# A change to a kernel

A Trainium2 kernel in raw Bass. Each change is traced through the code before it is run; then its result is given, and at the end why.

## The inputs

From the reference program:

~~~python
D_MODEL = 1024
BATCH = 1
SEQ = 256
DEPTH = 1
D_MIX = D_MODEL
D_CONV = D_MIX // 2
CONV_GROUPS = 8
D_GLA = D_MIX - D_CONV
GLA_HEADS = 4
HEAD_V = D_GLA // GLA_HEADS
HEAD_K = HEAD_V // 2
D_GLA_K = GLA_HEADS * HEAD_K
GATE_RANK = 16
GATE_NORMALIZER = 16.0
CHUNK = 64
D_FF = 2816
CONV_WIDTH = 3
EPS = 1e-6
SPLIT_SIZES = (D_CONV, D_CONV, D_CONV,
               D_GLA_K, D_GLA_K, D_GLA, D_GLA,
               GATE_RANK, GATE_RANK)
D_IN = sum(SPLIT_SIZES)
DEPTH_2 = 2
HEAD_DIM = 64
N_HEADS_TOTAL = D_MODEL // HEAD_DIM
N_HEADS_FOX = N_HEADS_TOTAL // 2
N_HEADS_SB = N_HEADS_TOTAL - N_HEADS_FOX
N_HEADS_SWA = N_HEADS_TOTAL
N_KV_SWA = max(1, N_HEADS_SWA // 8)
WINDOW = 128
Q_BLOCK = 128
ROPE_THETA = 500000.0
ROPE_DIM = HEAD_DIM // 4
D_FF_2 = ((8 * D_MODEL // 3 + 127) // 128) * 128
N_EXPERTS = 8
TOP_K = 2
D_FF_EXPERT = 7 * D_MODEL // 2
D_PLE = 256
LN_EPS = 1e-5
N_EVEN = (DEPTH_2 + 1) // 2
N_ODD = DEPTH_2 // 2
DEEPNORM_ALPHA = (2.0 * DEPTH_2) ** 0.25
def setup_inputs(seed=0):
    out = dict(first_inputs(seed))
    for name, value in second_inputs(seed + 1).items():
        if name != "x":
            out[name + "_2"] = value
    return out
def setup_inputs(seed=0):
    import zlib
    import numpy as np
    out = dict(_drawn_inputs(seed))
    spreads = {}
    factors = {'gate_bias_fwd': 3.655, 'gate_bias_bwd': 3.135, 'c_sinks_2': 7.821, 'router_b_2': 6.476}
    for name, (base, spread) in spreads.items():
        noise = np.random.default_rng([zlib.crc32(name.encode()), seed]).standard_normal(out[name].shape)
        drawn = base * np.exp(spread * noise) if base else spread * noise
        out[name] = jnp.asarray(drawn.astype(out[name].dtype))
    for name, factor in factors.items():
        out[name] = (out[name] * factor).astype(out[name].dtype)
    return out
~~~

## The kernel

This version passes the check below. Parts that the changes do not touch are left out, as marked.

~~~python
from contextlib import ExitStack
import concourse.bass as bass
from concourse import mybir
ALU = mybir.AluOpType
ACT = mybir.ActivationFunctionType
# ... lines 6 to 11 stand in the diff
SEQ, D = 256, 1024
NT = SEQ // P
KD = D // P
NB = 512
RING = 4
CHUNK = 2048
D_HALF = 512
GLA_HEADS, HEAD_K, HEAD_V, GLA_CHUNK, RANK = 4, 64, 128, 64, 16
N_GK = GLA_HEADS * HEAD_K
C_GB, C_GC, C_GV, C_Q, C_K, C_V, C_GO, C_LR = 0, 512, 1024, 1536, 1792, 2048, 2560, 3072
D_IN = 3104
D_FF = 2816
KF = D_FF // P
KP = -(-D_FF // 512)
RMS_EPS, LN_EPS = 1e-6, 1e-5
DH = 64
N_AB = 8
FOX_W = N_AB * DH
AB_IN = 6 * FOX_W + N_AB
AB_QA, AB_KA, AB_VA, AB_FA = 0, FOX_W, 2 * FOX_W, 3 * FOX_W
AB_QS, AB_KS, AB_VS = 3 * FOX_W + N_AB, 4 * FOX_W + N_AB, 5 * FOX_W + N_AB
N_SWA, N_KV = 16, 2
SWA_IN = (N_SWA + 2 * N_KV) * DH
SWA_K, SWA_V = N_SWA * DH, (N_SWA + N_KV) * DH
ROPE_HALF = 8
N_EXP, D_EXP, D_PLE = 8, 3584, 256
KE = D_EXP // P
ITEMS = N_EXP + 3
ALPHA = 4.0 ** 0.25
SB_SETS = 3
SCW = 3 * P
NEG = -1.0e30
DECAY = 1.0 / 16.0
N_STREAM = ["w_lr", "w_in", "w_out", "w_up", "w_down", "ab_in", "ab_out", "ffn_up", "ffn_down", "ple0", "qkv", "c_out",
            "moe", "ple1"]
def weight_plan(w):
    def wide(m, k, n0, n):
        step = min(k, CHUNK // n) if n < NB else CHUNK // NB
        return (n0, n, [(k0, min(step, k - k0), m) for k0 in range(0, k, step)])
    def project(m, k, n):
        return [wide(m, k, n0, min(NB, n - n0)) for n0 in range(0, n, NB)]
    def gated(m):
        out = []
        for n0 in range(0, D_FF, NB):
            n = min(NB, D_FF - n0)
            out += [wide(m, KD, n0, n), wide(m, KD, D_FF + n0, n)]
        return out
    def ple(i):
        return [wide(w["ple_proj"][i], D_PLE // P, n0, NB) for n0 in range(0, D, NB)] + \
            [wide(w["ple_gate"][i], KD, n0, NB) for n0 in range(0, D, NB)]
    return [
        ("w_lr", [wide(w["w_in"], KD, C_LR, 2 * RANK)]),
        ("w_in", project(w["w_in"], KD, C_LR)), ("w_out", project(w["w_out"], KD, D)),
        ("w_up", gated(w["w_up"])), ("w_down", project(w["w_down"], KF, D)),
        ("ab_in", project(w["ab_in"], KD, AB_IN)), ("ab_out", project(w["ab_out"], KD, D)),
        ("ffn_up", gated(w["ffn_up"])), ("ffn_down", project(w["ffn_down"], KF, D)),
        ("ple0", ple(0)),
        ("qkv", project(w["qkv"], KD, SWA_IN)), ("c_out", project(w["c_out"], KD, D)),
        ("moe", []), ("ple1", ple(1)),
    ]
MOE_PAIRS = D_EXP // NB
MOE_DOWN = [4] * 6 + [2, 2]
MOE_UP_CHUNKS = MOE_PAIRS * 4
MOE_CHUNKS = MOE_UP_CHUNKS + 2 * len(MOE_DOWN)
def build(nc, a, out, upto="end"):
    weights = dict(
        w_in=a["w_in"][0], w_out=a["w_out"][0], w_up=a["w_up"][0], w_down=a["w_down"][0],
        ab_in=a["ab_w_in_2"][0], ab_out=a["ab_w_out_2"][0], ffn_up=a["ffn_w_gate_up_2"][0],
        ffn_down=a["ffn_w_down_2"][0], qkv=a["c_w_qkv_2"][0], c_out=a["c_w_out_2"][0],
        ple_gate=[a["ple_w_gate_2"][0], a["ple_w_gate_2"][1]],
        ple_proj=[a["ple_w_proj_2"][0], a["ple_w_proj_2"][1]],
    )
    moe_up, moe_down = a["moe_w_gate_up_2"][0], a["moe_w_down_2"][0]
    stop = len(N_STREAM) if upto == "end" else N_STREAM.index(upto) + 1
    plan = weight_plan(weights)[:stop]
    live = set(N_STREAM[:stop])
    phase, chunk0 = {}, {}
    c = b = 0
    for name, blocks in plan:
        phase[name], chunk0[name] = [], c
        for n0, n, pieces in blocks:
            phase[name].append((b, c, n0, n, pieces))
            b, c = b + 1, c + len(pieces)
    N_STATIC = c
    width = {cc + i: n * nk for bl in phase.values() for _, cc, _, n, ps in bl for i, (_, nk, _) in enumerate(ps)}
    LOOPS = {"w_in": (3, 2 * NB), "ab_in": (3, 2 * NB), "w_up": (5, NB), "ffn_up": (5, NB)}
    with ExitStack() as ctx:
        free = [-(-nc.sbuf_base // 64) * 64]
        TOP = 229344
        def nbytes(shape):
            n = 4
            for s in shape[1:]:
                n *= s
            return -(-n // 32) * 32
        def at(name, shape, dt, offset):
            assert offset + nbytes(shape) <= TOP, (name, offset + nbytes(shape), TOP)
            return nc.alloc_sbuf_tensor_at(name, shape, dt, offset=offset)
        def sb(name, shape, dt=F32):
            t = at(name, shape, dt, free[0])
            free[0] += nbytes(shape)
            return t
        def layout(first, *specs):
            made = []
            for name, shape, dt in specs:
                made.append(at(name, shape, dt, first))
                first += nbytes(shape)
            return made
        sems = {}
        def S(name):
            if name not in sems:
                sems[name] = ctx.enter_context(nc.semaphore(name))
            return sems[name]
        w_raw = sb("w_raw", [P, RING, CHUNK])
        w_hi = sb("w_hi", [P, RING, CHUNK], F32R)
        w_lo = sb("w_lo", [P, RING, CHUNK], F32R)
        x = sb("x", [P, NT, D])
# ... lines 128 to 135 stand in the diff
        tri_fwd = sb("tri_fwd", [P, P])
        tri_bwd = sb("tri_bwd", [P, P])
        slot_row = sb("slot_row", [P, P])
        head_gain = sb("head_gain", [P, HEAD_V])
        rb_row = sb("rb_row", [P, N_EXP])
        stat = sb("stat", [P, 16])
        bn = sb("bn", [P, NT, 2, 6])
        route = sb("route", [P, 256])
        route_u = sb("route_u", [P, NT, 8], U32)
        route_i = sb("route_i", [P, 4], I32)
        at_xt = free[0]
        at_phase = at_xt + 2 * nbytes([P, KD, SEQ])
        xt_hi, xt_lo = layout(at_xt, ("xt_hi", [P, KD, SEQ], F32R), ("xt_lo", [P, KD, SEQ], F32R))
        (junk,) = layout(at_xt, ("junk", [P, NT, D], F32))
        (p0, logd, tmp0, cum, e1, e2, e3, qk0, conv_w, gate_w, dec, ss8) = layout(
            at_phase, ("p0", [P, NT, D_IN], F32), ("logd", [P, NT, NB], F32), ("tmp0", [P, NT, NB], F32),
            ("cum", [P, 4, SEQ], F32), ("e1", [P, 4, SEQ], F32), ("e2", [P, 4, SEQ], F32),
            ("e3", [P, 4, SEQ], F32), ("qk0", [P, 4, SEQ], F32), ("conv_w", [P, 3, D_HALF], F32),
            ("gate_w", [2 * RANK + 1, 2 * N_GK], F32), ("dec", [P, 4, 4], F32), ("ss8", [P, 3, 8], F32))
        o_logd = at_phase + nbytes([P, NT, D_IN])
        (kout, st, lrt) = layout(
            o_logd, ("kout", [P, NT, NB], F32),
            ("st", [P, 2, 2, 2 * NT, P], F32),
            ("lrt", [2 * RANK + 1, SEQ], F32))
        (state, q_half) = layout(
            at_xt, ("state", [P, 4, 4, HEAD_V], F32), ("q_half", [P, 2, 4, SEQ], F32))
        (ht_hi, ht_lo, ug, uv, cw, cw_rows) = layout(
            at_phase, ("ht_hi", [P, KF, SEQ], F32R), ("ht_lo", [P, KF, SEQ], F32R), ("ug", [P, 4, SEQ], F32),
            ("uv", [P, 4, SEQ], F32), ("cw", [P, 3, 2 * KF], F32), ("cw_rows", [2 * KF, 3, P], F32))
        (p1, qk1, pt, stick, mask_fox, neg_head, ct, fbias, lf, cq, smx, mask_sb, keep_sb) = layout(
            at_phase, ("p1", [P, NT, AB_IN], F32), ("qk1", [P, 8, SEQ], F32), ("pt", [P, 2, SCW], F32),
            ("stick", [P, SB_SETS, 2, SCW], F32), ("mask_fox", [P, SCW], F32), ("neg_head", [P, N_AB, P], F32),
            ("ct", [P, SEQ], F32), ("fbias", [P, N_AB], F32), ("lf", [P, 3, NT, N_AB], F32),
            ("cq", [P, NT, N_AB], F32), ("smx", [P, 6, NT, N_AB], F32), ("mask_sb", [P, SCW], F32),
            ("keep_sb", [P, SCW], F32))
        (s_all,) = layout(at_xt, ("s_all", [P, N_AB, SCW], F32))
        (p2, qk2, pt2, mask_swa, kdup, rope, rtmp, smx2, sink, s_more) = layout(
            at_phase, ("p2", [P, NT, SWA_IN], F32), ("qk2", [P, 10, SEQ], F32), ("pt2", [P, 2, SCW], F32),
            ("mask_swa", [P, SCW], F32), ("kdup", [P, NT, N_KV, 2, DH], F32),
            ("rope", [P, 2, NT, ROPE_HALF], F32), ("rtmp", [P, 4, NT, 18 * ROPE_HALF], F32),
            ("smx2", [P, 2, 6, NT, 8], F32), ("sink", [P, N_SWA], F32), ("s_more", [P, N_AB, SCW], F32))
# ... lines 177 to 182 stand in the diff
            ("xg_lo", [P, KD, P], F32R), ("mh_hi", [P, KE, P], F32R), ("mh_lo", [P, KE, P], F32R),
            ("mg", [P, NB], F32), ("mh", [P, 2, NB], F32), ("rw", [P, KD, N_EXP], F32))
        (ys_hi, ys_lo, sel, selt, gslot) = layout(
            at_xt, ("ys_hi", [P, D], F32R), ("ys_lo", [P, D], F32R), ("sel", [P, NT, P], F32R),
            ("selt", [P, SEQ], F32R), ("gslot", [P, 1], F32))
        psum = ctx.enter_context(nc.psum_tensor("psum", [P, 8, NB], F32))
        acc = [[psum[:, 2 * s + t, :] for t in range(NT)] for s in range(2)]
        scr = psum[:, 4:8, :]
        def sb_bank(g, u):
            return psum[:, (4, 6, 0)[g % SB_SETS] + u, :]
        def sb_banks(g):
            b_ = (4, 6, 0)[g % SB_SETS]
            return psum[:, b_:b_ + 2, 0:SCW]
        def acc_t(s, c_):
            return psum[:, 2 * s + c_ // 2, (c_ % 2) * SEQ:(c_ % 2 + 1) * SEQ]
        def acc_tall(s, nc_):
            return psum[:, 2 * s:2 * s + -(-nc_ // 2), :].rearrange("p b (f n) -> p (b f) n", n=SEQ)
        N_BEFORE_MOE = chunk0.get("moe", N_STATIC)
        R_ITEM = MOE_CHUNKS // RING
        def item_width(k):
            down = MOE_UP_CHUNKS <= k < MOE_CHUNKS
            return NB * MOE_DOWN[(k - MOE_UP_CHUNKS) % len(MOE_DOWN)] if down else CHUNK
        block = ctx.enter_context(nc.Block())
        class Place:
            chunk, cap, looping = 0, N_BEFORE_MOE, False
        def split_loop(eng, name, body, me=None, unroll=False):
            bl = phase[name]
            if name in LOOPS and not unroll:
                trips, _ = LOOPS[name]
                with eng.Fori(0, trips) as i:
                    if me:
                        me.looping, before = True, me.chunk
                    body(bl[0:2], i)
                if me:
                    assert me.chunk == before + RING
                    me.looping, me.chunk = False, before + RING * trips
                bl = bl[2 * trips:]
            for i in range(0, len(bl), 2):
                body(bl[i:i + 2], 0)
        def ncol(name, n0, r):
            return n0 if isinstance(r, int) else r * LOOPS[name][1] + n0
        def sl(n0, n):
            return slice(n0, n0 + n) if isinstance(n0, int) else bass.ds(n0, n)
        def wait_used(eng, c, r=0):
            eng.wait_ge(S("w_used"), RING + c + RING * r)
        def wait_evacuated(eng, bb, r=0):
            eng.wait_ge(S(f"acc_free{bb % 2}"), bb // 2 + 2 + r)
        def last_block(name):
            return phase[name][-1][0]
        def wait_phase_evacuated(eng, name):
            wait_evacuated(eng, last_block(name))
            if len(phase[name]) > 1:
                wait_evacuated(eng, last_block(name) - 1)
        @block.sync
        def _(sp):
            for t in range(NT):
                sp.dma_start(x[:, t, :], a["x"][0, t * P:(t + 1) * P, :]).then_inc(S(f"x_landed{t}"), 16)
            def load(k, r, src, nk, n):
                sp.wait_ge(S("lo_ready"), k + 1 + RING * r)
                sp.dma_start(w_raw[:, k % RING, 0:nk * n].rearrange("p (k n) -> p k n", n=n), src)\
                  .then_inc(S(f"w_landed{k % RING}"), 16)
            def loads(name, r0=0):
                def body(blocks, r):
                    for _, cc, n0, n, ps in blocks:
                        for i, (k0, nk, m) in enumerate(ps):
                            load(cc + i, r + r0, m[k0 * P:(k0 + nk) * P, sl(ncol(name, n0, r), n)]
                                 .rearrange("(k p) n -> p k n", p=P), nk, n)
                split_loop(sp, name, body)
            for name in N_STREAM[:min(stop, N_STREAM.index("moe"))]:
                loads(name)
            if "moe" in live:
                def expert(e, r):
                    k = N_BEFORE_MOE
                    for j in range(MOE_PAIRS):
                        for n0 in (j * NB, D_EXP + j * NB):
                            for k0 in (0, 4):
                                load(k, r, moe_up[bass.ds(e, 1), k0 * P:(k0 + 4) * P, n0:n0 + NB]
                                     .rearrange("e (k p) n -> p (e k) n", p=P), 4, NB)
                                k += 1
                    for n0 in (0, NB):
                        k0 = 0
                        for nk in MOE_DOWN:
                            load(k, r, moe_down[bass.ds(e, 1), k0 * P:(k0 + nk) * P, n0:n0 + NB]
                                 .rearrange("e (k p) n -> p (e k) n", p=P), nk, NB)
                            k, k0 = k + 1, k0 + nk
                with sp.Fori(0, N_EXP) as i:
                    expert(i, i * R_ITEM)
                sp.wait_ge(S("routed"), 1)
                n_items = sp.value_load(route_i[0:1, 3:4], min_val=N_EXP, max_val=ITEMS)
                for j in range(ITEMS - N_EXP):
                    with sp.If(n_items > N_EXP + j):
                        e = sp.value_load(route_i[0:1, j:j + 1], min_val=0, max_val=N_EXP - 1)
                        expert(e, (N_EXP + j) * R_ITEM)
                    sp.end_ifs()
                if "ple1" in live:
                    loads("ple1", n_items * R_ITEM)
            for q in range(2):
                sp.wait_ge(S("ple_added"), 3 + q)
                sp.dma_start(out[0, :, q * NB:(q + 1) * NB].rearrange("(t p) n -> p t n", p=P), x[:, :, q * NB:(q + 1) * NB])\
                  .then_inc(S("out_landed"), 16)
            sp.wait_ge(S("out_landed"), 32)
        def kv_place(g, c_):
            order = [[(0, 0), (1, 0), (0, 2), (1, 2), (2, 2), (3, 2)], [(0, 1), (1, 1), (2, 3), (3, 3), (2, 1), (3, 1)]]
            i = order[c_ % 2].index((g, c_))
            return scr[:, 2 * (c_ % 2) + i // 4, (i % 4) * P:(i % 4 + 1) * P]
        gains = [("norm_mix_pre", 0), ("norm_mix_post", 0), ("norm_ffn_pre", 0), ("norm_ffn_post", 0),
                 ("ln_mix_g_2", 0), ("ln_mix_b_2", 0), ("ln_ffn_g_2", 0), ("ln_ffn_b_2", 0),
                 ("ln_mix_g_2", 1), ("ln_mix_b_2", 1), ("ln_ffn_g_2", 1), ("ln_ffn_b_2", 1)]
        @block.gpsimd
        def _(pool):
            def one(ins):
                pool.drain()
            def gain_row(i):
                if i >= 2:
                    pool.wait_ge(S("gain_used"), i - 1)
                g, l = gains[i]
                pool.dma_start(gain[:, i % 2, :], a[g][l:l + 1, :].broadcast_to([P, D]))\
                    .then_inc(S(f"gain_landed{i % 2}"), 16)
            def keep(t, pattern, first, per_row, fill=0.0, op=ALU.is_ge):
                one(pool.affine_select(out=t, in_=t, pattern=pattern, compare_op=op, fill=fill, base=first,
# ... lines 303 to 308 stand in the diff
                               base=0, channel_multiplier=1).then_inc(S("ident_ready"), 1)
            pool.dma_start(conv_w[:], a["conv_a"].broadcast_to([P, 3, D_HALF])).then_inc(S("conv_w_landed"), 16)
            pool.dma_start(head_gain[:], a["gla_head_norm"].broadcast_to([P, HEAD_V])).then_inc(S("head_gain_landed"), 16)
            pool.dma_start(rb_row[:], a["router_b_2"].broadcast_to([P, N_EXP])).then_inc(S("rb_landed"), 16)
            pool.memset(gate_w[:], 0.0)
            for t, v in ((ones, 1.0), (tri_incl, 1.0), (tri_excl, 1.0), (neg_from, -1.0), (neg_ones, -1.0),
                         (tri_fwd, DECAY), (tri_bwd, DECAY)):
                pool.memset(t[:], v)
            pool.iota(slot_row[:], pattern=[[1, P]], base=0, channel_multiplier=0,
                      allow_small_or_imprecise_dtypes=True)
            one(None)
            for src, r, cc in (("gate_up_fwd", 0, 0), ("gate_up_bwd", RANK, N_GK)):
                pool.dma_start(gate_w[r:r + RANK, cc:cc + N_GK], a[src][0]).then_inc(S("gate_w_landed"), 16)
            for src, cc in (("gate_bias_fwd", 0), ("gate_bias_bwd", N_GK)):
                pool.dma_start(gate_w[2 * RANK:2 * RANK + 1, cc:cc + N_GK], a[src]).then_inc(S("gate_w_landed"), 16)
            keep(tri_incl[:], [[1, P]], 0, -1)
            keep(tri_excl[:], [[1, P]], -1, -1)
            keep(neg_from[:], [[-1, P]], 0, 1)
            keep(tri_fwd[:], [[1, P]], 0, -1)
            keep(tri_bwd[:], [[-1, P]], 0, 1)
            keep(tri_fwd[:, GLA_CHUNK:P], [[0, P - GLA_CHUNK]], -GLA_CHUNK, 1)
            keep(tri_bwd[:, 0:GLA_CHUNK], [[0, GLA_CHUNK]], GLA_CHUNK - 1, -1)
            pool.drain().then_inc(S("tri_ready"), 1)
            for bb in (1, 2, 3):
                wait_evacuated(pool, bb)
            pool.wait_ge(S("conv_w_landed"), 16)
            gc, gv = p0[:, :, C_GC:C_GC + D_HALF], p0[:, :, C_GV:C_GV + D_HALF]
            ya = y[:, :, 0:D_HALF]
            one(pool.tensor_tensor(gc, gc, gv, ALU.mult))
            pool.memset(gv, 0.0)
            one(pool.memset(ya, 0.0))
            for dst, src in ((gv[1:P, :, :], gc[0:P - 1, :, :]), (gv[0:1, 1:2, :], gc[P - 1:P, 0:1, :]),
                             (ya[0:P - 1, :, :], gc[1:P, :, :]), (ya[P - 1:P, 0:1, :], gc[0:1, 1:2, :])):
                pool.dma_start(dst, src).then_inc(S("shift_landed"), 16)
            pool.wait_ge(S("shift_landed"), 64)
            for dst, tap in ((ya, 2), (gv, 0), (gc, 1)):
                for t in range(NT):
                    pool.tensor_tensor(dst[:, t, :], dst[:, t, :], conv_w[:, tap, :], ALU.mult)
            one(None)
            one(pool.tensor_tensor(gv, gv, gc, ALU.add))
            one(pool.tensor_tensor(ya, ya, gv, ALU.add))
            pool.tensor_tensor(ya, ya, p0[:, :, C_GB:C_GB + D_HALF], ALU.mult).then_inc(S("ya_ready"), 1)
            if "w_up" in live:
                pool.wait_ge(S("t_source"), 2 * NT)
                pool.dma_start(cw_rows[:], a["conv_ffn"][0].rearrange("j (k p) -> k j p", p=P)).then_inc(S("cw_landed"), 16)
                pool.dma_start(rw[:], a["router_w_2"][0].rearrange("(k p) e -> p k e", p=P)).then_inc(S("rw_landed"), 16)
                pool.dma_start(pn[:], a["p_2"][0, 0].rearrange("(t p) n -> p t n", p=P)).then_inc(S("p_landed"), 16)
            gain_row(2)
            if "w_up" in live:
                gain_row(3)
            if "ab_in" in live:
                for i in (4, 5):
                    gain_row(i)
                wait_phase_evacuated(pool, "w_down")
                pool.dma_start(fbias[:], a["ab_b_f_2"].broadcast_to([P, N_AB])).then_inc(S("fbias_landed"), 16)
                for t, v in ((mask_fox[:], 0.0), (mask_sb[:], 0.0), (keep_sb[:], 1.0), (neg_head[:], -1.0), (ct[:], 0.0)):
                    pool.memset(t, v)
                one(None)
                keep(mask_fox[:, 0:P], [[-1, P]], 0, 1, NEG)
                keep(mask_fox[:, P:SCW], [[-1, SEQ]], P, 1, NEG)
                for t, fill in ((mask_sb, NEG), (keep_sb, 0.0)):
                    keep(t[:, 0:SEQ], [[1, SEQ]], -1, -1, fill)
                    keep(t[:, SEQ:SCW], [[1, P]], -1, -1, fill)
                keep(neg_head[:], [[1, N_AB], [0, P]], 0, -1, 0.0)
                keep(neg_head[:], [[-1, N_AB], [0, P]], 0, 1, 0.0)
                pool.drain().then_inc(S("ab_masks_ready"), 1)
            if "ffn_up" in live:
                for i in (6, 7):
                    gain_row(i)
            if "qkv" in live:
                pool.wait_ge(S("p_t"), 1)
                pool.dma_start(pn[:], a["p_2"][1, 0].rearrange("(t p) n -> p t n", p=P)).then_inc(S("p_landed"), 16)
# ... lines 381 to 394 left out
        def _(act):
# ... lines 396 to 431 left out
            def squares(name):
                for bb, cc, n0, n, ps in phase[name]:
                    round_to(cc + len(ps) + 2)
                    wait_used(act, cc + len(ps))
                    for t in range(NT):
                        col = 8 + NT * (n0 // NB) + t
# ... lines 438 to 484 left out
            def up_conv(blocks, r):
                (bg, cg, n0, n, _), (bv, cv, _, _, _) = blocks
                j, nc_ = n0 // NB, n // P
# ... lines 488 to 556 left out
            def up_gated(blocks, r):
                (bg, cg, n0, n, _), (bv, cv, _, _, _) = blocks
                j, nc_ = n0 // NB, n // P
# ... lines 560 to 623 left out
            def item(i):
# ... lines 625 to 641 left out
                for n in range(2):
# ... lines 643 to 646 left out
                    copy(ys_hi[:, n * NB:(n + 1) * NB], psum[:, 4 + n, :], scale=gslot[:, 0:1])\
# ... lines 648 to 669 left out
        def _(dve):
# ... lines 671 to 706 left out
            def rms_after(n, i, name, done):
# ... lines 708 to 712 left out
                for t in range(NT):
                    for bb, _, n0, w_, _ in phase[name]:
# ... lines 715 to 721 left out
            def add_half(h, part):
                cols = slice(h * NB, (h + 1) * NB)
# ... lines 724 to 728 left out
            def follow_add(name):
                for bb, cc, n0, n, ps in phase[name]:
                    round_to(cc + len(ps) + 2)
                    wait_used(dve, cc + len(ps))
                    add_half(n0 // NB, lambda t: acc[bb % 2][t])
# ... lines 734 to 830 left out
            def up_conv(blocks, r):
                (bg, cg, n0, n, _), (bv, cv, _, _, _) = blocks
                j, nc_ = n0 // NB, n // P
# ... lines 834 to 949 left out
            def up_gated(blocks, r):
                (bg, cg, n0, n, _), (bv, cv, _, _, _) = blocks
                j, nc_ = n0 // NB, n // P
# ... lines 953 to 1031 left out
            def item(i):
# ... lines 1033 to 1048 left out
                for n in range(2):
# ... lines 1050 to 1053 left out
                    o = slice(n * NB, (n + 1) * NB)
# ... lines 1055 to 1076 left out
            if "moe" in live:
# ... lines 1078 to 1140 left out
                    TT(tmp8, pick, eid8, ALU.mult)
                    dve.drain()
                    dve.reduce_sum(eidf[:, k:k + 1], tmp8, AX_X)
                    for src, dst in ((rank1, sc), (comb, cc_)):
                        TT(hot1, src, pick.unsqueeze(1).broadcast_to([P, NT, N_EXP]), ALU.mult)
                        dve.drain()
                        dve.reduce_sum(dst[:, :, N_EXP + k], hot1, AX_X)
                        dve.drain()
                    TS(sc[:, :, N_EXP + k], sc[:, :, N_EXP + k], -1.0 - P, None, ALU.add)
                    dve.drain()
                dve.tensor_copy(route_i[:, 0:3], eidf[:, 0:3])
                dve.drain().then_inc(S("routed"), 1)
                n_items = dve.value_load(route_i[0:1, 3:4], min_val=N_EXP, max_val=ITEMS)
                with dve.Fori(0, ITEMS) as i:
                    with dve.If(i < n_items):
                        item(i)
                    dve.end_ifs()
                me.cap = N_STATIC
                for t in range(NT):
                    for h in range(2):
                        dve.bn_stats(bn[:, t, h, :], y[:, t, h * NB:(h + 1) * NB])
                layer_norm(7, 10, y)
            if "ple1" in live:
                r = n_items * R_ITEM
                me.chunk += RING
                ple(1, 10, r)
        @block.tensor
        def _(pe):
            pe.sem_inc(S("w_used"), RING)
            mm = pe.matmul
            def products(bl, r, hi, lo, r4=None, used=None):
                bb, cc, n0, n, ps = bl
                ra = 0 if r4 is not None else r
                rc = r if r4 is None else r4
                pe.wait_ge(S(f"acc_free{bb % 2}"), bb // 2 + 1 + ra)
                kmax = ps[-1][0] + ps[-1][1] - 1
                for i, (k0, nk, _) in enumerate(ps):
                    slot = (cc + i) % RING
                    pe.wait_ge(S("lo_ready"), RING + cc + i + 1 + RING * rc)
                    if used:
                        used(k0)
                    for kk in range(nk):
                        k = k0 + kk
                        wh = w_hi[:, slot, kk * n:(kk + 1) * n]
                        wl = w_lo[:, slot, kk * n:(kk + 1) * n]
                        for t in range(NT):
                            o = acc[bb % 2][t][:, 0:n]
                            mm(o, hi(k, t), wh, start=(k == 0), stop=False)
                            mm(o, hi(k, t), wl, start=False, stop=False)
                            m = mm(o, lo(k, t), wh, start=False, stop=(k == kmax))
                    m.then_inc(S("w_used"), 1)
            def products_t(bl, r):
                bb, cc, n0, n, ps = bl
                pe.wait_ge(S(f"acc_free{bb % 2}"), bb // 2 + 1 + r)
                for i, (k0, nk, _) in enumerate(ps):
                    slot = (cc + i) % RING
                    pe.wait_ge(S("lo_ready"), RING + cc + i + 1 + RING * r)
                    for kk in range(nk):
                        k = k0 + kk
                        for c_ in range(n // P):
                            cols = slice(kk * n + c_ * P, kk * n + (c_ + 1) * P)
                            o = acc_t(bb % 2, c_)
                            mm(o, w_hi[:, slot, cols], xt_hi[:, k, :], start=(k == 0 and c_ % 2 == 0), stop=False,
                               skip_group_check=True)
                            mm(o, w_hi[:, slot, cols], xt_lo[:, k, :], start=False, stop=False, skip_group_check=True)
                            m = mm(o, w_lo[:, slot, cols], xt_hi[:, k, :], start=False, stop=(k == KD - 1),
                                   skip_group_check=True)
                    m.then_inc(S("w_used"), 1)
            xh = lambda k, t: xt_hi[:, k, t * P:(t + 1) * P]
            xl = lambda k, t: xt_lo[:, k, t * P:(t + 1) * P]
            hh = lambda k, t: ht_hi[:, k, t * P:(t + 1) * P]
# ... lines 1212 to 1226 stand in the diff
            operand(0, y)
            project("w_lr", xh, xl)
            wait_phase_evacuated(pe, "w_lr")
            for t in range(NT):
                i = turn(scr[0:2 * RANK, 0, t * P:(t + 1) * P], p0[:, t, C_LR:C_LR + 2 * RANK])
            i.then_inc(S("lr_t"), 1)
            pe.wait_ge(S("lrt_ready"), 1)
            pe.wait_ge(S("lrt_ones"), 1)
            pe.wait_ge(S("gate_w_landed"), 64)
            for t in range(NT):
                i = mm(scr[:, 2 + t, :], lrt[:, t * P:(t + 1) * P], gate_w[:], start=True, stop=True)
            i.then_inc(S("gate_pre"), 1)
            project("w_in", xh, xl)
            wait_phase_evacuated(pe, "w_in")
            pe.wait_ge(S("logd_ready"), 1)
            pe.wait_ge(S("tri_ready"), 1)
            for g in range(4):
                for t in range(NT):
                    o = (g % 2) * SEQ + t * P
                    i = mm(psum[:, 2 + g // 2, o:o + P], logd[:, t, g * P:(g + 1) * P], (tri_fwd if g < 2 else tri_bwd)[:],
                           start=True, stop=True)
            i.then_inc(S("cum_t"), 1)
            for f in range(4):
                for t in range(NT):
                    i = turn(scr[:, 1 + f // 2, (f % 2) * SEQ + t * P:(f % 2) * SEQ + (t + 1) * P],
                             p0[:, t, C_Q + f * P:C_Q + (f + 1) * P])
            i.then_inc(S("qk_t"), 1)
            pe.wait_ge(S("q_in"), 1)
            pe.wait_ge(S("k_in"), 1)
            for d in range(2):
                for h in range(GLA_HEADS):
                    lane = slice(HEAD_K * (h % 2), HEAD_K * (h % 2 + 1))
                    for t in range(NT):
                        o = ((h // 2) * NT + t) * P
                        i = mm(psum[:, 2 * d + h % 2, o:o + P], e2[lane, 2 * d + h // 2, t * P:(t + 1) * P],
                               e1[lane, 2 * d + h // 2, t * P:(t + 1) * P], start=True, stop=True)
                i.then_inc(S("gla_scores"), 1)
            pe.wait_ge(S("k_out"), 1)
            for t in range(NT):
                for g in range(4):
                    i = turn(scr[:, 3 * t, g * P:(g + 1) * P], e3[:, g, t * P:(t + 1) * P])
                i.then_inc(S("kout_t"), 1)
            pe.wait_ge(S("kout_ready"), 2)
            for g in range(4):
                for c_ in ((0, 1, 2) if g < 2 else (3, 2, 1)):
                    lane = slice(GLA_CHUNK * (c_ % 2), GLA_CHUNK * (c_ % 2 + 1))
                    for hp in range(2):
                        h = 2 * (g % 2) + hp
                        i = mm(kv_place(g, c_)[HEAD_K * hp:HEAD_K * (hp + 1), :],
                               kout[lane, c_ // 2, g * P + hp * HEAD_K:g * P + (hp + 1) * HEAD_K],
                               p0[lane, c_ // 2, C_V + h * HEAD_V:C_V + (h + 1) * HEAD_V], start=True, stop=True)
            i.then_inc(S("gla_kv"), 1)
            pe.wait_ge(S("st_ready"), 2)
            pe.wait_ge(S("q_half_ready"), 1)
            pe.wait_ge(S("state_ready"), 1)
            for t in range(NT):
                for h in range(GLA_HEADS):
                    o = psum[:, 2 * t + h % 2, (h // 2) * HEAD_V:(h // 2 + 1) * HEAD_V]
                    v = p0[:, t, C_V + h * HEAD_V:C_V + (h + 1) * HEAD_V]
                    lane = slice(HEAD_K * (h % 2), HEAD_K * (h % 2 + 1))
                    parts = [(st[:, d, h % 2, (h // 2) * NT + t, :], v) for d in range(2)]
                    for c_ in (2 * t, 2 * t + 1):
                        for d in range(2):
                            if c_ != (0 if d == 0 else 3):
                                g = 2 * d + h // 2
                                parts.append((q_half[lane, c_ % 2, g, t * P:(t + 1) * P], state[lane, g, c_, :]))
                    for k, (l, r_) in enumerate(parts):
                        i = mm(o, l, r_, start=(k == 0), stop=(k == len(parts) - 1))
                i.then_inc(S("gla_o"), 1)
            operand(1, y)
            project("w_out", xh, xl)
            def up(blocks, r):
                for b_ in blocks:
                    products_t(b_, r)
            if "w_up" in live:
                pe.wait_ge(S("cw_landed"), 16)
                wait_phase_evacuated(pe, "w_out")
                for j in range(3):
                    i = pe.transpose(psum[:, 0, j * 2 * KF:(j + 1) * 2 * KF], cw_rows[:, j, :], ident[0:2 * KF, 0:2 * KF])
                i.then_inc(S("cw_turned"), 1)
                operand(2, y)
                pe.wait_ge(S("cw_ready"), 1)
                split_loop(pe, "w_up", up)
            if "w_down" in live:
                project("w_down", hh, hl, lambda k0: pe.wait_ge(S("ht_ready"), k0 // 4 + 1))
            def scores(q, queries, keys):
                for h in range(8):
                    if q or h >= 4:
                        pe.wait_ge(S("at_s"), 8 * q + h - 3 if h >= 4 else 8 * q)
                    b_ = scr[:, h % 4, :]
                    for t, (c0, c1) in enumerate(((0, P), (P, SCW))):
                        i = mm(b_[:, c0:c1], queries(h)[:, t * P:(t + 1) * P], keys(h)[:, 0:c1 - c0], start=True, stop=(q > 0))
# ... lines 1319 to 1324 stand in the diff
                    if q and h == 0:
                        pe.wait_ge(S("at_y"), q)
                    o = slice(h * DH, (h + 1) * DH)
                    mm(psum[:, 2, o], pt_[:, h % 2, 0:P], values(h, 0), start=True, stop=True)
                    mm(psum[:, 3, o], pt_[:, h % 2, P:SEQ], values(h, 0), start=True, stop=False)
                    return mm(psum[:, 3, o], pt_[:, h % 2, SEQ:SCW], values(h, 1), start=False, stop=True)
                for h in range(8):
                    pe.wait_ge(S("at_p"), 8 * q + h + 1)
                    if 8 * q + h >= 2:
                        pe.wait_ge(S("at_pt"), 8 * q + h - 1)
                    for k in range(3):
                        i = turn(psum[:, h % 2, k * P:(k + 1) * P], probs[:, h, k * P:(k + 1) * P])
                    i.then_inc(S("at_t"), 1)
                    if h:
                        pv(h - 1)
                pv(7).then_inc(S("at_o"), 1)
            if "ab_in" in live:
                def turn_qk(g, cq_, ck_):
                    for tile in range(4):
                        for f in range(2):
                            for t in range(NT):
                                c_ = (cq_ if tile < 2 else ck_) + (2 * (tile % 2) + f) * P
                                i = turn(scr[:, tile, f * SEQ + t * P:f * SEQ + (t + 1) * P], p1[:, t, c_:c_ + P])
                        i.then_inc(S("ab_t"), 1)
                    pe.wait_ge(S("qk1_ready"), 4 * (g + 1))
                operand(3, x)
                project("ab_in", xh, xl)
                wait_phase_evacuated(pe, "ab_in")
                turn_qk(0, AB_QA, AB_KA)
                pe.wait_ge(S("lf_ready"), 1)
                l0, l1 = lf[:, 2, 0, :], lf[:, 2, 1, :]
                mm(psum[:, 0, 0:N_AB], tri_incl[:], l0, start=True, stop=True)
                mm(psum[:, 0, N_AB:2 * N_AB], ones[:], l0, start=True, stop=False)
                mm(psum[:, 0, N_AB:2 * N_AB], tri_incl[:], l1, start=False, stop=True)
                mm(psum[0:N_AB, 1, 0:P], l0, tri_incl[:], start=True, stop=True)
                mm(psum[0:N_AB, 1, P:SEQ], l0, ones[:], start=True, stop=False)
                mm(psum[0:N_AB, 1, P:SEQ], l1, tri_incl[:], start=False, stop=True).then_inc(S("lf_cum"), 1)
                def qh(h):
                    return qk1[DH * (h % 2):DH * (h % 2 + 1), h // 2, :]
                def kh(h):
                    return qk1[DH * (h % 2):DH * (h % 2 + 1), 4 + h // 2, :]
                pe.wait_ge(S("fox_cum_ready"), 1)
                scores(0, qh, kh)
                pe.wait_ge(S("at_s"), 8)
                turn_qk(1, AB_QS, AB_KS)
                def breaks(g):
                    for u in range(2):
                        h = 2 * g + u
                        mm(sb_bank(g, u)[:, 0:SEQ], kh(h)[:, 0:P], qh(h), start=True, stop=True)
                        i = mm(sb_bank(g, u)[:, SEQ:SCW], kh(h)[:, P:SEQ], qh(h)[:, P:SEQ], start=True, stop=True)
                    i.then_inc(S("sb_z"), 1)
                def exponents(g):
                    pe.wait_ge(S("sb_sp"), g + 1)
                    for u in range(2):
                        o = sb_bank(g, u)
                        s0, s1 = stick[:, g % SB_SETS, u, 0:SEQ], stick[:, g % SB_SETS, u, SEQ:SCW]
                        h = 2 * g + u
                        mm(o[:, 0:SEQ], kh(h)[:, 0:P], qh(h), start=True, stop=False)
                        mm(o[:, P:SEQ], neg_ones[:], s1, start=False, stop=False, skip_group_check=True)
                        mm(o[:, 0:SEQ], neg_from[:], s0, start=False, stop=True)
                        mm(o[:, SEQ:SCW], kh(h)[:, P:SEQ], qh(h)[:, P:SEQ], start=True, stop=False)
                        i = mm(o[:, SEQ:SCW], neg_from[:], s1, start=False, stop=True)
                    i.then_inc(S("sb_exponent"), 1)
                def weigh(g):
                    pe.wait_ge(S("sb_a"), g + 1)
                    for u in range(2):
                        h = 2 * g + u
                        o = slice(h * DH, (h + 1) * DH)
                        v = lambda t: p1[:, t, AB_VS + h * DH:AB_VS + (h + 1) * DH]
                        a_ = stick[:, g % SB_SETS, u, :]
                        mm(psum[:, 2, o], a_[:, 0:P], v(0), start=True, stop=True)
                        mm(psum[:, 3, o], a_[:, P:SEQ], v(0), start=True, stop=False)
# ... lines 1397 to 1474 left out
            def item(i):
                c0, r = N_BEFORE_MOE, i * R_ITEM
                pe.wait_ge(S("xg_ready"), i + 1)
                def chunk(k, o, hi, lo, k0, nk, first, last):
                    pe.wait_ge(S("lo_ready"), RING + c0 + k + 1 + RING * r)
                    slot = (c0 + k) % RING
                    for kk in range(nk):
                        wh, wl = (w[:, slot, kk * NB:(kk + 1) * NB] for w in (w_hi, w_lo))
# ... lines 1483 to 1520 left out
                for t in range(NT):
                    for n in range(2):
                        for q, part in enumerate((ys_hi, ys_lo)):
                            m = mm(psum[:, 4 * t + n, :], selt[:, t * P:(t + 1) * P], part[:, n * NB:(n + 1) * NB],
# ... lines 1525 to 1528 left out
            if "moe" in live:
# ... lines 1530 to 1541 left out
                mm(scr[:, 1, 8:16], ones[:], sm(0), start=True, stop=False)
                mm(scr[:, 1, 8:16], tri_excl[:], sm(1), start=False, stop=True)
                mm(scr[:, 1, 16:24], ones[:], sm(0), start=True, stop=False)
                mm(scr[:, 1, 16:24], ones[:], sm(1), start=False, stop=True).then_inc(S("ranks"), 1)
# ... lines 1546 to 1583 left out
~~~

## The check

Each version is built for the chip and then run in the instruction-level simulator with its race detector on. The run must end, and the outputs must be finite and agree with the reference within bounds. A version can fail by a data race, a semaphore race, a deadlock, NaN or inf, wrong values, a read of memory that it has not written, or a refusal by the build. The simulator fills memory that was never written with NaN and refuses most reads of bytes that still belong to an earlier tile.

## Change 1, to the kernel above

~~~diff
--- before.py
+++ after.py
@@ -6,6 +6,7 @@
 F32 = mybir.dt.float32
 F32R = mybir.dt.float32r
 I32 = mybir.dt.int32
+BF16 = mybir.dt.bfloat16
 U32 = mybir.dt.uint32
 AX_X = mybir.AxisListType.X
 P = 128
@@ -128,8 +129,9 @@
         y = sb("y", [P, NT, D])
         gain = sb("gain", [P, 2, D])
         ident = sb("ident", [P, P])
-        ones = sb("ones", [P, P])
-        tri_incl = sb("tri_incl", [P, P])
+        ones_tri = sb("ones_tri", [P, 2 * P])
+        ones, tri_incl = ones_tri[:, 0:P], ones_tri[:, P:2 * P]
+        busy = ones_tri[:].bitcast(BF16)
         tri_excl = sb("tri_excl", [P, P])
         neg_from = sb("neg_from", [P, P])
         neg_ones = sb("neg_ones", [P, P])
@@ -177,6 +179,7 @@
         (pn, ppt_hi, ppt_lo) = layout(
             TOP - 3 * nbytes([P, NT, D_PLE]), ("pn", [P, NT, D_PLE], F32), ("ppt_hi", [P, 2, SEQ], F32R),
             ("ppt_lo", [P, 2, SEQ], F32R))
+        (busy_first,) = layout(at_phase, ("busy_first", [P, NB], BF16))
         (sig, p_out) = layout(at_phase, ("sig", [P, 2, NT, NB], F32), ("p_out", [P, NT, D], F32))
         (xn_hi, xn_lo, xg_hi, xg_lo, mh_hi, mh_lo, mg, mh, rw) = layout(
             at_phase, ("xn_hi", [P, NT, D], F32R), ("xn_lo", [P, NT, D], F32R), ("xg_hi", [P, KD, P], F32R),
@@ -303,6 +306,7 @@
                                        channel_multiplier=per_row))
             gain_row(0)
             gain_row(1)
+            pool.memset(busy_first[:], 1.0).then_inc(S("busy_ready"), 1)
             pool.memset(ident[:], 0.0)
             one(None)
             pool.affine_select(out=ident[:], in_=ident[:], pattern=[[-1, P]], compare_op=ALU.not_equal, fill=1.0,
@@ -1212,15 +1216,29 @@
             hl = lambda k, t: ht_lo[:, k, t * P:(t + 1) * P]
             def turn(o, i):
                 return pe.transpose(o, i, ident[:])
+            def keep_warm(n, bank=7, of=busy):
+                for _ in range(n):
+                    mm(psum[:, bank, :], of[:, 0:P], of[:], start=True, stop=True)
+            BEFORE = (20, 14, 18, 24, 18, 28, 4, 14, 18, 28, 24)
             def operand(m, src):
                 if m == 0:
+                    pe.wait_ge(S("busy_ready"), 1)
+                    keep_warm(BEFORE[m], 7, busy_first)
                     pe.wait_ge(S("ident_ready"), 1)
-                for t in range(NT):
+                else:
+                    if m == 1:
+                        pe.wait_ge(S("tri_ready"), 1)
+                    keep_warm(BEFORE[m])
+                for t in range(NT):
+                    if t and m:
+                        keep_warm(4)
                     pe.wait_ge(S("t_source"), NT * m + t + 1)
                     for g in range(2):
                         for k in range(4):
                             i = turn(scr[:, 2 * t + g, k * P:(k + 1) * P], src[:, t, (4 * g + k) * P:(4 * g + k + 1) * P])
                         i.then_inc(S("t_ready"), 1)
+                if m not in (0, 6, 10):
+                    keep_warm(7, 3)
                 pe.wait_ge(S("xt_ready"), 4 * (m + 1))
             def project(name, hi, lo, used=None):
                 split_loop(pe, name, lambda blocks, r: [products(b_, r, hi, lo, used=used) for b_ in blocks])
@@ -1319,6 +1337,8 @@
                         if q == 0:
                             i = mm(b_[:, c0:c1], neg_head[:, h, :], ct[:, 0:c1 - c0], start=False, stop=True)
                     i.then_inc(S("at_qk"), 1)
+                    if h < 4:
+                        keep_warm(2, 1)
             def attend(q, probs, values, pt_):
                 def pv(h):
                     pe.wait_ge(S("at_pt"), 8 * q + h + 1)
~~~

### Trace

1. Hunks in order.
- `BF16` alias added.
- `ones` and `tri_incl` become views of `ones_tri` [P, 256] fp32, and `busy` is its bf16 view.
- `busy_first` [P, 512] bf16 is placed at `at_phase`.
- Pool memsets `busy_first` and increments a new semaphore, `busy_ready`.
- `keep_warm` adds dummy matmuls into bank 7 (before a transpose set, and between t=0 and t=1), and into bank 3 after the set unless m is 0, 6 or 10.
- `operand` gains waits on `busy_ready` (m=0) and `tri_ready` (m=1).
- `scores` gains `keep_warm(2, 1)`, which writes bank 1 after h=0..3.

2. Space and views. Two [P,128] fp32 tiles took 512 + 512 bytes per partition; `ones_tri` takes 1024, so later offsets are unchanged. `ones[:]`, `tri_incl[:]` and `tri_incl` inside `keep` re-slice a view of the same 128 columns. The bitcast turns 256 fp32 into 512 bf16, so `of[:, 0:P]` is 128 stationary columns and `of[:]` 512 moving ones. The fp32 product fills exactly one 2 KiB bank, the largest output the Trainium skill's PSUM page allows one matmul. Both operands are bf16 in SBUF. 1.0f splits into bf16 0.0 and 1.0, and zeros stay zero: all finite.

3. Who writes `busy_first` before its read? `pool.memset(busy_first[:], 1.0).then_inc(S("busy_ready"), 1)` covers all 1024 bytes, and PE waits `busy_ready` at 1 before the 20 matmuls of m=0. The semaphore has one increment and one wait.

4. Do its bytes collide with `p0`? They are p0[:, 0, 0:256], the first gate columns. Those are filled by the evacuation of `w_in` block 0. `w_lr` writes from column 3072 on. That evacuation follows products that PE issues after the dummy matmuls, and the skill says MATMULs start and complete in program order. Pool's `gate_w` and `conv_w` lie at later offsets of the same layout. The memset itself precedes them in Pool's queue. No earlier printed access touches those bytes.

5. Who writes `busy` before its first read, at m=1? Memsets of `ones` and `tri_incl`, then `keep(tri_incl...)`, then `pool.drain().then_inc(S("tri_ready"), 1)`. PE waits `tri_ready` already before the `cum_t` matmuls and again in `operand`. It is a static tile outside the phase area, and no printed line rewrites it.

6. Bank 7 at m=0: is it in use? Nothing precedes on PE. The later transposes to banks 4..7 follow on the same engine.

7. Bank 7 at m=1: the dummies now run before the `t_source` wait, so could a reader of bank 7 still be live? Its last PE writers are `kout_t` at scr[:, 3] (t=1) and `kv_place`: for odd chunks i=4,5, namely (2,1) and (3,1), land in scr[:, 3]. The first is followed by `kout_ready` at 2. The second feeds `state`, and PE waits `state_ready` before the output matmuls, which read the states built from those products. The evacuation body is not printed, but a state that PE multiplies by must have had its products read.

8. Bank 7 at m=2, 3, 5: the last use is the previous operand's t=1, g=1 transposes. That call ends with `pe.wait_ge(S("xt_ready"), 4 * (m + 1))`: 8 for m=1, 12 for m=2. Four arrivals per operand match four `t_ready` increments. Between these operands the printed projections and `products_t` use `acc`, banks 0..3 only. The reads are therefore complete.

9. Bank 7 at m=4. Sticks use `sb_bank`: g=0 banks 4,5; g=1 banks 6,7; g=2 banks 0,1; g=3 banks 4,5. Bank 7 belongs to g=1,u=1, and `weigh(1)` waits `sb_a` at 2, after the exponent is turned into the weights that matmul consumes. The fox score banks were released by `pe.wait_ge(S("at_s"), 8)`. The call order to `operand(4)` is in left-out lines.

10. Bank 7 at m=8. Score h=3 and h=7 use it; `attend` waits `at_p` at 8q+8 for its last head, so the scores have been consumed as probabilities. For m=6, 7, 9, 10 the callers are left out; m=7 and 9 follow an operand whose `xt_ready` wait closes it, unless a hidden line reuses the bank. In MoE the printed outputs are banks 4+n and 4t+n: 0, 1, 4, 5.

11. The middle call `keep_warm(4)` comes when t=1. Transposes of t=0 are in scr[:, 0] and [:, 1], banks 4 and 5, being read elsewhere. Bank 7 is different, and the t=1 transposes that overwrite it follow on PE. `start=True` clears bits only in bank 7; a fresh transpose overwrites.

12. Bank 3 after the transposes: it is acc[1][1], and the dummies come ahead of the `acc_free` wait in `products`. Could the previous block still be being read? By then PE has waited `t_source` at 2m+2. For m=1, y's second tile is derived from `gla_o` bank 3. For m=2, `wait_phase_evacuated(pe, "w_out")` already passed. For m=3, `rms_after` loops every block of `w_down` per t before x is ready. For m=5 and 9, `follow_add` takes acc[bb % 2][t] of both blocks into the norm source. For m=4 and 8, psum[:, 3] holds attention outputs from which y comes. The source tile cannot be complete while its bank is unread; ACT's `squares` likewise feed the statistic. Exempting 6 and 10 fits gating, where a projection may sit in the accumulators.

13. Bank 1 in `scores`. At q=0 it last held `lf_cum` results; `fox_cum_ready` is waited first, and `ct`, which the score matmul reads, comes from them. `attend` transposes at h%2=1 use bank 1 as well; `pv(7)` waits `at_pt` at 8q+8, after the h=7 copy out. If both score calls come first, the `qkv` evacuation must have preceded, since the queries are transposes of it. No accumulation group is open in bank 1: the dummies have start and stop both true, and the score group in banks 4..7 closed before them.

14. Deadlock: the two new waits depend only on Pool's early work. Pool reaches the `tri_ready` drain with no wait on PE: `gain_row(0)` and `gain_row(1)` skip the `gain_used` wait. No cycle appears.

15. Weighing. No printed line gives a failure. The riskiest new access is the bank-3 write ahead of `acc_free`, closed by `pe.wait_ge(S("t_source"), NT * m + t + 1)`; next is bank 7 before `t_source`, closed by `xt_ready`, `state_ready`, `sb_a` and `at_p`. The residual risk is hidden readers around m=6 and m=10. The forecast is a pass.

Verdict before the run: it passes the check (chance of passing: 86 in 100).

### Result

The version passed the check. It also gave the right result on a Trainium2 chip.

## Why change 1 passed

A near version failed with a data race:

~~~text
RaceCondition: Single-core race (core 0)
WRITE(gate_w_84) without proper synchronization with prior op READ(first_busy_125) which is PE instruction #20, but this WRITE is only synchronized with PE instructions through #0.
Prior Instruction I-4608 :  PE Matmult out=[dt.float32@psum_set+3584:[[4096, 128], [1, 512]]] in=[dt.bfloat16@first_busy_125_set:[[512, 128], [1, 512]], dt.bfloat16@first_busy_125_set:[[512, 128], [1, 128]]] start_tensor_calc=True stop_tensor_calc=True tile_size=(128, 128) tile_position=(0, 0) 
Current Instruction I-1667 :  PL Memset out=[dt.float32@gate_w_84_set:[[512, 33], [1, 512]]] mode=Const constant=0 
~~~

From that version to this one:

~~~diff
--- before.py
+++ after.py
@@ -130,7 +130,7 @@
         gain = sb("gain", [P, 2, D])
         ident = sb("ident", [P, P])
-        busy = at("busy", [P, NB], BF16, free[0])
-        ones = sb("ones", [P, P])
-        tri_incl = sb("tri_incl", [P, P])
+        ones_tri = sb("ones_tri", [P, 2 * P])
+        ones, tri_incl = ones_tri[:, 0:P], ones_tri[:, P:2 * P]
+        busy = ones_tri[:].bitcast(BF16)
         tri_excl = sb("tri_excl", [P, P])
         neg_from = sb("neg_from", [P, P])
@@ -180,5 +180,5 @@
             TOP - 3 * nbytes([P, NT, D_PLE]), ("pn", [P, NT, D_PLE], F32), ("ppt_hi", [P, 2, SEQ], F32R),
             ("ppt_lo", [P, 2, SEQ], F32R))
-        (first_busy,) = layout(TOP - 3 * nbytes([P, NT, D_PLE]), ("first_busy", [P, NB], BF16))
+        (busy_first,) = layout(at_phase, ("busy_first", [P, NB], BF16))
         (sig, p_out) = layout(at_phase, ("sig", [P, 2, NT, NB], F32), ("p_out", [P, NT, D], F32))
         (xn_hi, xn_lo, xg_hi, xg_lo, mh_hi, mh_lo, mg, mh, rw) = layout(
@@ -307,5 +307,5 @@
             gain_row(0)
             gain_row(1)
-            pool.memset(first_busy[:], 1.0).then_inc(S("busy_ready"), 1)
+            pool.memset(busy_first[:], 1.0).then_inc(S("busy_ready"), 1)
             pool.memset(ident[:], 0.0)
             one(None)
@@ -1224,5 +1224,5 @@
                 if m == 0:
                     pe.wait_ge(S("busy_ready"), 1)
-                    keep_warm(BEFORE[m], 7, first_busy)
+                    keep_warm(BEFORE[m], 7, busy_first)
                     pe.wait_ge(S("ident_ready"), 1)
                 else:
~~~

The easiest place to break was the storage of `busy_first`. Pool fills it and PE reads it in 20 dummy matmuls, and nothing makes Pool wait for those reads before its next writes.

In the near version the tile sat at `TOP - 3 * nbytes([P, NT, D_PLE])`. The message pairs PE's bf16 matmul on `first_busy` with Pool's `pool.memset(gate_w[:], 0.0)`, which was synchronized with PE only through #0. So the two names shared bytes there. The absolute overlap cannot be summed, since `nc.sbuf_base` is not printed.

The line that keeps this version clear of that race is `(busy_first,) = layout(at_phase, ("busy_first", [P, NB], BF16))`. Its 1024 bytes are the first 256 columns of `p0`, while `gate_w` starts 59648 bytes later in the same layout. The next writer of those columns is the evacuation of `w_in` block 0. It needs products that PE issues after the dummies, and the Trainium skill says MATMULs start and complete in program order. The evacuation's own wait is left out.

The deciding rule comes from the message: a write over bytes still being read by another engine needs a semaphore path from the reader. `busy_ready` orders only the memset before the reads, not the reads before a later write.

The trace in hindsight. Step 4 decided it: it found `p0`'s first columns under `busy_first`, placed `gate_w` at a later offset, and put the next write behind PE's own products. Step 14's fact that Pool runs to `tri_ready` without waiting on PE is also why the near placement raced.

Step 15 ranks the bank-3 write as riskiest; the near run instead exposes the storage closed in step 4.

Step 12 gives no argument for m=7, although `if m not in (0, 6, 10)` admits it. Left-out lines or guesses carry step 4's evacuation wait, step 8 for m=5, the call orders in steps 9, 10 and 13, and step 12's producers. The pass settles these doubts for the simulated run; the correct chip result covers that run only.

To carry over. When a scratch tile is laid over a phase's storage, list every later writer of those bytes on each engine and find the wait that puts it after the last read; a semaphore that only announces the fill does not do this.
